# AdaLN block with mLSTM and differential attention branches, gated output projection

A Trainium2 kernel in Tile, and a series of changes to it. Each change is traced through the code, then its result is given.

The kernel normalises and modulates the tokens in four groups of 512, splits the result into high and low float32r parts, and multiplies by weights split the same way, mostly as three products per term. `Program` does not issue instructions at once: `note` records each operation with its lane, an estimated cost, and the set of earlier operations whose cells it conflicts with. `order` then list-schedules the five lanes from these dependencies, and `issue` emits the operations in the resulting order under `tc.manual_schedule()`. Most on-chip data lives in two hand-partitioned arenas, `ar` for split operands and `af` mostly for plain float32, in which offsets such as `MST`, `RAW` and `TMP` are reused by successive phases. PSUM comes from fixed tiles handed out mostly in rotation by `psum`, so correctness rests on the cell tracking and on no phase overwriting data that is still to be read.

## The inputs

The reference program's inputs, by name, type and shape:

~~~text
x: float32 [1, 2048, 1024]
c: float32 [1, 1024]
norm_w: float32 [1, 1024]
w_ada: float32 [1, 1024, 3072]
b_ada: float32 [1, 3072]
w_in: float32 [1, 1024, 9224]
b_i: float32 [1, 4]
b_f: float32 [1, 4]
conv_q_w: float32 [1, 4, 1024]
conv_k_w: float32 [1, 4, 1024]
m_norm_w: float32 [1, 1024]
lambda_q1: float32 [1, 64]
lambda_k1: float32 [1, 64]
lambda_q2: float32 [1, 64]
lambda_k2: float32 [1, 64]
a_norm_w: float32 [1, 128]
rel_bias: float32 [32, 8]
w_out: float32 [1, 2048, 1024]
final_norm_w: float32 [1024]
~~~

## The kernel

This version passes the check below. Parts that the changes do not touch are left out, as marked.

~~~python
import heapq
import numpy as np
import concourse.bass as bass
import concourse.tile as tile
from concourse import mybir
F32 = mybir.dt.float32
F32R = mybir.dt.float32r
AF = mybir.ActivationFunctionType
ALU = mybir.AluOpType
AX = mybir.AxisListType
PSUM = bass.MemoryType.PSUM
DRAM = bass.MemoryType.DRAM
P = 128
S = 2048
D = 1024
NT = S // P
KT = D // P
MH = 4
MD = 256
AH = 8
EPS = 1e-6
BIG = 1e30
C_MQ, C_MK, C_MV, C_MO, C_MZ, C_MI = 0, 1024, 2048, 3072, 4096, 5120
C_AQ = 5128
C_AK, C_AV, C_AZ = C_AQ + 1024, C_AQ + 2048, C_AQ + 3072
def bucket_table():
# ... lines 27 to 30 left out
    b = np.where(n < 16, n, large)
    t = np.zeros((33, 384), np.float32)
    for xx in range(383):
        nn = 255 - xx
        if nn >= 0:
            t[b[nn], xx] = 1.0
        else:
            t[32, xx] = 1.0
    t[32, 383] = 1.0
    return t
NR = 36864
NF = 14888
ATT = 16384
W0 = 28672
MST = 8192
SML = 10272
RAW = 11296
TMP = 13344
def shaped(a, shape):
    if len(shape) == 2:
        return a.rearrange("p (a b) -> p a b", a=shape[0])
    if len(shape) == 3:
        return a.rearrange("p (a b c) -> p a b c", a=shape[0], b=shape[1])
    return a
class Lane:
    def __init__(self, prog, name):
        self.prog, self.name = prog, name
    def __getattr__(self, method):
        def note(*args, **kwargs):
            self.prog.note(self.name, method, args, kwargs)
        return note
class Program:
    LANES = ("tensor", "vector", "scalar", "gpsimd", "sync")
    CELL = {"SB": 32, "PSUM": 512, "DRAM": 512}
    SELF = {"tensor": 0.0, "vector": 130.0, "scalar": 150.0, "gpsimd": 130.0, "sync": 0.0}
    CROSS = {"tensor": 420.0, "vector": 180.0, "scalar": 200.0, "gpsimd": 180.0, "sync": 100.0}
    def __init__(self):
        self.ops = []
        self.wrote, self.read = {}, {}
        self.shift = 0
        for n in self.LANES:
            setattr(self, n, Lane(self, n))
    def cells(self, ap):
        space = str(ap.space).split(".")[-1]
        name = ap.tensor.name
        dims = [(st, n) for st, n in ap.ap if st != 0 and n > 1]
        if space == bass.MemoryType.DRAM:
            if name.startswith(("in_", "out_")):
                return
            unit, base, low, high = self.CELL[space], ap.offset, 0, 0
        else:
            unit = self.CELL[space]
            pitch, parts = ap.ap[0]
            p0, base = divmod(ap.offset, pitch)
            dims = [(st, n) for st, n in ap.ap[1:] if st != 0 and n > 1]
            low, high = p0 // 32, (p0 + parts - 1) // 32
        span = 1
        if dims and dims[-1][0] == 1:
            span = dims.pop()[1]
        starts = [base]
        for st, n in dims:
            if st <= span:
                span += st * (n - 1)
            else:
                starts = [b + st * j for b in starts for j in range(n)]
        for q in range(low, high + 1):
            for b in starts:
                for c in range(b // unit, (b + span - 1) // unit + 1):
                    yield (name, q, c)
    @staticmethod
    def width(ap):
        n = 1
        for d in ap.shape[1:]:
            n *= d
        return n
    def cost(self, lane, method, out, ins, kwargs):
        n = self.width(out)
        if lane == "sync":
            return 530.0
        if lane == "tensor":
            if method == "transpose":
                return 109.0
            if ins[0].dtype == F32R:
                return max(108.0, 3 + n / 2.4)
            return 2 * max(108.0, 3 + n / 1.2)
        if lane == "scalar":
            aps = sum(isinstance(kwargs.get(k), bass.AP) for k in ("scale", "bias", "accum_out"))
            return 100.0 + n / 1.2 + 93.0 * aps
        n = max(n, max((self.width(a) for a in ins), default=0))
        if lane == "gpsimd":
            two = method in ("tensor_tensor",)
            return 160.0 + n * (2.25 if two else 0.9)
        if method in ("tensor_scalar", "tensor_copy") and bass.MemoryType.PSUM not in str(ins[0].space):
            return 130.0 + n * 0.53
        if method == "reciprocal":
            return 70.0 + n * 8
        return 130.0 + n * 1.042
    def note(self, lane, method, args, kwargs):
        rest = list(args)
        out = kwargs["out"] if "out" in kwargs else rest.pop(0)
        rest += [v for n, v in kwargs.items() if n not in ("out", "accum_out")]
        outs = [out] + ([kwargs["accum_out"]] if "accum_out" in kwargs else [])
        ins = [a for a in rest if isinstance(a, bass.AP)]
        k = len(self.ops)
        deps = set()
        rc = {c for a in ins for c in self.cells(a)}
        wc = {c for a in outs for c in self.cells(a)}
        for c in rc:
            if c in self.wrote:
                deps.add(self.wrote[c])
        for c in wc:
            if c in self.wrote:
                deps.add(self.wrote[c])
            deps.update(self.read.get(c, ()))
        for c in rc:
            self.read.setdefault(c, []).append(k)
        for c in wc:
            self.wrote[c] = k
            self.read[c] = []
        deps.discard(k)
        size = 4.0 * self.width(out) * out.shape[0]
        self.ops.append((lane, method, args, kwargs, self.cost(lane, method, out, ins, kwargs),
                         deps, k + self.shift, size))
    def order(self):
        ops = self.ops
        users = [[] for _ in ops]
        left = [len(o[5]) for o in ops]
        for k, o in enumerate(ops):
            for d in o[5]:
                users[d].append(k)
        ready = [0.0] * len(ops)
        self.t0, self.t1 = {}, {}
        soon = {n: [] for n in self.LANES}
        now = {n: [] for n in self.LANES}
        free = {n: 0.0 for n in self.LANES}
        dma = 0.0
        for k, o in enumerate(ops):
            if left[k] == 0:
                heapq.heappush(soon[o[0]], (0.0, k))
        done = []
        while len(done) < len(ops):
            best, lane = None, None
            for n in self.LANES:
                if now[n]:
                    t = free[n]
                elif soon[n]:
                    t = max(free[n], soon[n][0][0])
                else:
                    continue
                if best is None or t < best:
                    best, lane = t, n
            while soon[lane] and soon[lane][0][0] <= best:
                k = heapq.heappop(soon[lane])[1]
                heapq.heappush(now[lane], (ops[k][6], k))
            k = heapq.heappop(now[lane])[1]
            o = ops[k]
            end = best + o[4]
            free[lane] = end
            if lane == "sync":
                dma = max(dma, best + 1300.0) + o[7] / 340.0
                end = dma + 900.0
                self.t1[k] = end
            done.append(k)
            self.t0[k] = best
            for u in users[k]:
                lat = self.SELF[lane] if ops[u][0] == lane and lane != "sync" else self.CROSS[lane]
                ready[u] = max(ready[u], end + lat)
                left[u] -= 1
                if left[u] == 0:
                    heapq.heappush(soon[ops[u][0]], (ready[u], u))
        return done
    def issue(self, nc):
        for k in self.order():
            lane, method, args, kwargs = self.ops[k][:4]
            getattr(getattr(nc, lane), method)(*args, **kwargs)
class K:
    def __init__(self, tc, ins, out):
        self.tc = tc
        self.nc = Program()
        self.i = ins
        self.out = out
    def r(self, off, shape):
        return shaped(self.ar[:, off:off + int(np.prod(shape))], shape)
    def f(self, off, shape, dt=F32, parts=P):
        a = self.af[0:parts, off:off + int(np.prod(shape))]
        return shaped(a if dt is F32 else a.bitcast(dt), shape)
    def split(self, hi, lo, src, scale=1.0, lo_eng=None):
        nc = self.nc
        nc.scalar.activation(hi, src, AF.Copy, scale=scale)
        hf = hi.bitcast(F32)
        if scale == 1.0:
            (lo_eng or nc.vector).tensor_tensor(lo, src, hf, op=ALU.subtract)
        else:
            nc.vector.scalar_tensor_tensor(lo, src, scale, hf, op0=ALU.mult, op1=ALU.subtract)
    def build(self):
        tc, nc = self.tc, self.nc
        with tc.tile_pool(name="cst", bufs=1) as cst, \
             tc.tile_pool(name="ps", bufs=1, space=PSUM) as ps, \
             tc.tile_pool(name="dr", bufs=1, space=DRAM) as dr, \
             tc.manual_schedule():
            self.cst, self.ps, self.dr = cst, ps, dr
            self.scratch()
            self.ar = cst.tile([P, NR], F32R, name="ar")
            self.af = cst.tile([P, NF], F32, name="af")
            self.banks()
            self.constants()
            self.columns()
            self.load_x(0)
            for g in range(4):
                self.adaln(g)
                self.make_h(0, (2 * g, 2 * g + 1))
            self.load_x(1)
            self.make_h(1)
            self.spill_h(0)
            self.spill_h(1)
            self.phase_a(0)
            self.gate_rows(0)
            self.late_constants()
            self.bias_tiles()
            self.out_gate()
            self.load_x(2)
            self.load_x(3)
            self.make_h(2)
            self.make_h(3)
# ... lines 255 to 266 left out
    def scratch(self):
        dr = self.dr
        def d(name, shape):
            return dr.tile(shape, F32, name=name)
# ... lines 271 to 284 left out
    def banks(self):
        ps = self.ps
        self.ring = {
            "S": [ps.tile([P, 1024], F32, name=f"ps_S{j}") for j in range(2)],
            "tr": [ps.tile([P, 512], F32, name="ps_tr")],
            "pv": [ps.tile([P, 512], F32, name="ps_pv")],
            "pj": [ps.tile([P, 512], F32, name=f"ps_pj{j}") for j in range(2)],
        }
        self.ring["mm"] = [t[:, j * 512:(j + 1) * 512] for t in self.ring["S"] for j in range(2)]
        self.ring["hh"] = self.ring["mm"] + self.ring["tr"] + self.ring["pv"]
        self.turn = {t: 0 for t in self.ring}
    def psum(self, tag, name=None):
        r = self.ring[tag]
        self.turn[tag] += 1
        return r[self.turn[tag] % len(r)]
    def constants(self):
        nc, cst = self.nc, self.cst
        from concourse.masks import make_identity
        self.ident = cst.tile([P, P], F32, name="ident")
        make_identity(self.tc.nc, self.ident)
        self.ones = cst.tile([P, P], F32, name="ones")
        nc.gpsimd.memset(self.ones, 1.0)
        self.half = cst.tile([P, 8], F32, name="half")
        nc.gpsimd.memset(self.half, -0.5)
        self.tri = cst.tile([P, P], F32, name="tri")
        nc.gpsimd.affine_select(self.tri, self.ones, pattern=[[1, P]], compare_op=ALU.is_ge,
                                fill=0.0, base=0, channel_multiplier=-1)
        self.hst = cst.tile([P, 3, NT], F32, name="hst")
        self.halo = cst.tile([P, 16, 3], F32, name="halo")
        nc.gpsimd.memset(self.halo, 0.0)
    def late_constants(self):
        nc, cst = self.nc, self.cst
        cw = self.cols[:, 40:104]
        nc.vector.tensor_scalar(cw[:, 0:32], cw[:, 0:32], 1.0 / 64.0, None, op0=ALU.mult)
        self.cw = cw.rearrange("p (j k c) -> p j k c", j=2, k=4)
        self.mnw = self.cols[:, 32:40]
        nc.vector.tensor_scalar(self.mnw, self.mnw, 0.25, None, op0=ALU.mult)
        self.anw = self.cols[:, 104:105]
        nc.vector.tensor_scalar(self.anw, self.anw, 0.4, None, op0=ALU.mult)
        self.bif = cst.tile([P, 8], F32, name="bif")
        nc.sync.dma_start(out=self.bif[:, 0:4], in_=self.i["b_i"][0:1, :].to_broadcast([P, 4]))
        nc.sync.dma_start(out=self.bif[:, 4:8], in_=self.i["b_f"][0:1, :].to_broadcast([P, 4]))
        lq = self.f(MST, [4, 64])
        for j, nm in enumerate(("lambda_q1", "lambda_k1", "lambda_q2", "lambda_k2")):
            nc.sync.dma_start(out=lq[:, j, :], in_=self.i[nm][0:1, :].to_broadcast([P, 64]))
        lt = self.f(MST + 256, [2, 64])
        ls = cst.tile([P, 2], F32, name="ls")
        self.nlam = cst.tile([P, 1], F32, name="nlam")
        for j in range(2):
            nc.vector.tensor_tensor(lt[:, j, :], lq[:, 2 * j, :], lq[:, 2 * j + 1, :], op=ALU.mult)
        nc.vector.tensor_reduce(ls, lt, axis=AX.X, op=ALU.add)
        nc.scalar.activation(ls, ls, AF.Exp)
        nc.vector.tensor_tensor(self.nlam, ls[:, 1:2], ls[:, 0:1], op=ALU.subtract)
        nc.vector.tensor_scalar(self.nlam, self.nlam, -0.2, None, op0=ALU.add)
    def rsqrt(self, dst, src, scale, n, tmp):
        nc = self.nc
        nc.vector.tensor_scalar(tmp, src, scale, EPS, op0=ALU.mult, op1=ALU.add)
        nc.gpsimd.tensor_tensor(dst, tmp, self.half[:, :n], op=ALU.pow)
    def ht(self, slot, lo):
        return self.r(slot * 8192 + lo * 4096, [KT, 512])
    def wring(self, lo):
        return self.r(W0 + lo * 3072, [KT, 3 * P])
    def columns(self):
        nc, cst = self.nc, self.cst
        rows = self.f(RAW, [P], parts=105)
        at = 0
        for src in (self.i["c"][0], self.i["b_ada"][0, 0:2048], self.i["norm_w"][0], self.i["m_norm_w"][0],
                    self.i["conv_q_w"][0].rearrange("k c -> (k c)"),
                    self.i["conv_k_w"][0].rearrange("k c -> (k c)"), self.i["a_norm_w"][0]):
            n = src.shape[0] // P
            nc.sync.dma_start(out=rows[at:at + n, :], in_=src.rearrange("(k p) -> k p", p=P))
            at += n
        pt = self.psum("pj")
        nc.tensor.transpose(pt[:, 0:105], rows, self.ident[0:105, 0:105])
        self.cols = cst.tile([P, 105], F32, name="cols")
        nc.vector.tensor_copy(self.cols, pt[:, 0:105])
        c8 = self.cols[:, 0:8]
        th = cst.tile([P, KT], F32, name="cth")
        nc.scalar.activation(th, c8, AF.Tanh, scale=0.5)
        self.sc = cst.tile([P, KT], F32, name="sc")
        nc.vector.scalar_tensor_tensor(self.sc, th, 1.0, c8, op0=ALU.add, op1=ALU.mult)
        nc.vector.tensor_scalar(self.sc, self.sc, 0.5, None, op0=ALU.mult)
        self.shift = cst.tile([P, KT], F32, name="shift")
        self.gsc = cst.tile([P, KT], F32, name="gsc")
    def adaln(self, g):
        nc = self.nc
        acc = self.f(SML + 512 * (g % 2), [2, 256])
        for s in range(2):
            slab = self.f((0, 2048, MST)[(2 * g + s) % 3], [4, 2, 256])
            rows = self.i["w_ada"][0, s * 512:(s + 1) * 512, :]
            for q in range(2):
                c0 = q * 1024 + g * 256
                nc.sync.dma_start(out=slab[:, :, q, :],
                                  in_=rows[:, c0:c0 + 256].rearrange("(k p) c -> p k c", p=P))
            for j in range(4):
                k = 4 * s + j
                if k == 0:
                    nc.vector.tensor_scalar(acc, slab[:, j], self.sc[:, 0:1], None, op0=ALU.mult)
                else:
                    nc.vector.scalar_tensor_tensor(acc, slab[:, j], self.sc[:, k:k + 1], acc,
                                                   op0=ALU.mult, op1=ALU.add)
        pm = self.psum("pj")
        ks = slice(2 * g, 2 * g + 2)
        for q, dst in ((1, self.gsc), (0, self.shift)):
            for j in range(2):
                nc.tensor.matmul(pm[:, 2 * q + j:2 * q + j + 1], acc[:, q, j * P:(j + 1) * P], self.ones[:, 0:1],
                                 start=True, stop=True)
            nc.vector.tensor_tensor(dst[:, ks], pm[:, 2 * q:2 * q + 2],
                                    self.cols[:, 8 + 8 * q + 2 * g:10 + 8 * q + 2 * g], op=ALU.add)
        nc.vector.scalar_tensor_tensor(self.gsc[:, ks], self.gsc[:, ks], 1.0,
                                       self.cols[:, 24 + 2 * g:26 + 2 * g], op0=ALU.add, op1=ALU.mult)
    def load_x(self, tg):
        nc = self.nc
        x = self.i["x"][0]
        junk = self.f(TMP, [1024]) if tg else self.ring["S"][0]
        ss, tmp, rr = (self.hst[:, q, 4 * tg:4 * tg + 4] for q in range(3))
        for j in range(4):
            t = tg * 4 + j
            xt = self.f(4096 * (1 - tg % 2) + 1024 * j, [1024])
            nc.sync.dma_start(out=xt, in_=x[t * P:(t + 1) * P, :])
            nc.scalar.activation(junk, xt, AF.Square, accum_out=ss[:, j:j + 1])
            self.rsqrt(rr[:, j:j + 1], ss[:, j:j + 1], 1.0 / D, 1, tmp[:, j:j + 1])
            nc.vector.tensor_scalar(xt, xt, rr[:, j:j + 1], None, op0=ALU.mult)
    def make_h(self, tg, ks=range(KT)):
        nc = self.nc
        ybuf = [self.f((TMP if tg == 0 else MST) + 512 * j, [512]) for j in range(3)]
        xt = [self.f(4096 * (1 - tg % 2) + 1024 * j, [1024]) for j in range(4)]
        for k in ks:
            pt = self.psum("hh" if tg == 0 else "pj")
            for j in range(4):
                nc.tensor.transpose(pt[:, j * P:(j + 1) * P], xt[j][:, k * P:(k + 1) * P], self.ident)
            y = ybuf[k % 3]
            nc.scalar.activation(y, pt, AF.Identity, bias=self.shift[:, k:k + 1], scale=self.gsc[:, k:k + 1])
            hi = self.ht(tg % 2, 0)[:, k, :]
            nc.vector.tensor_copy(hi, y)
            eng = nc.vector if k % 2 else nc.gpsimd
            eng.tensor_tensor(self.ht(tg % 2, 1)[:, k, :], y, hi.bitcast(F32), op=ALU.subtract)
    def spill_h(self, tg):
        for lo in range(2):
            self.nc.sync.dma_start(out=self.dH[tg][lo], in_=self.ht(tg % 2, lo).bitcast(F32))
    def load_h(self, half):
        for tg in (2 * half, 2 * half + 1):
            for lo in range(2):
                self.nc.sync.dma_start(out=self.ht(tg % 2, lo).bitcast(F32), in_=self.dH[tg][lo])
    def out_gate(self):
        nc = self.nc
        ga, gb = self.f(4096, [1024]), self.f(5120, [1024])
        for k in range(KT):
            slab = self.f(6144 + 1024 * (k % 2), [1024])
            nc.sync.dma_start(out=slab, in_=self.i["w_ada"][0, k * P:(k + 1) * P, 2048:3072])
            if k == 0:
                nc.vector.tensor_scalar(ga, slab, self.sc[:, 0:1], None, op0=ALU.mult)
            else:
                nc.vector.scalar_tensor_tensor(ga, slab, self.sc[:, k:k + 1], ga, op0=ALU.mult, op1=ALU.add)
        nc.sync.dma_start(out=gb, in_=self.i["b_ada"][0:1, 2048:3072].to_broadcast([P, 1024]))
        for n in range(2):
            pg = self.psum("pv")
            cs = slice(n * 512, (n + 1) * 512)
            nc.tensor.matmul(pg, self.ones, ga[:, cs], start=True, stop=True)
            nc.vector.tensor_tensor(gb[:, cs], pg, gb[:, cs], op=ALU.add)
        nc.sync.dma_start(out=self.dB, in_=gb)
    def gate_rows(self, half):
        nc, cst = self.nc, self.cst
        G = self.r(34816, [KT, 16])
        if half == 0:
            gw = self.f(TMP + 1024, [KT, 8])
            nc.sync.dma_start(out=gw, in_=self.i["w_in"][0, :, C_MI:C_MI + 8].rearrange("(k p) c -> p k c", p=P))
            nc.vector.tensor_copy(G[:, :, 0:8], gw)
            nc.vector.tensor_tensor(G[:, :, 8:16], gw, G[:, :, 0:8].bitcast(F32), op=ALU.subtract)
            self.pre = cst.tile([P, NT, 8], F32, name="pre")
        gr = self.f(TMP, [1024], parts=16)
        for tg in range(2):
            pg = self.psum("tr")
            n = 0
            for k in range(KT):
# ... lines 460 to 463 left out
            nc.vector.tensor_copy(gr[:, tg * 512:(tg + 1) * 512], pg[0:16, :])
        pt = self.psum("tr")
        ptv = pt[:, 0:128].rearrange("p (c g) -> p c g", g=16)
        for c in range(8):
            nc.tensor.transpose(ptv[:, c, :], gr[:, c * P:(c + 1) * P], self.ident[0:16, 0:16])
        pre = self.pre[:, 8 * half:8 * half + 8, :]
        nc.vector.tensor_copy(pre, ptv[:, :, 8:16])
        nc.vector.tensor_tensor(pre, ptv[:, :, 0:8], pre, op=ALU.add)
    def gates(self):
        nc, cst = self.nc, self.cst
        ao = TMP
        def tmp_(n, parts=P):
            nonlocal ao
            a = self.f(ao, [n], parts=parts)
            ao += n
            return a
        pre = self.pre
        nc.vector.tensor_tensor(pre, pre, self.bif.unsqueeze(1).to_broadcast([P, NT, 8]), op=ALU.add)
        def t64(name):
            return cst.tile([P, 64], F32, name=name)
# ... lines 484 to 487 left out
        nc.vector.tensor_copy(w1.rearrange("p (c h) -> p c h", h=4), pre[:, :, 4:8])
        nc.vector.tensor_scalar(w2, w1, -1.0, None, op0=ALU.mult)
        nc.vector.tensor_tensor(w2, w1, w2, op=ALU.max)
        nc.scalar.activation(w2, w2, AF.Exp, scale=-1.0)
        nc.vector.tensor_scalar(w3, w2, 2.0, None, op0=ALU.add)
        nc.vector.reciprocal(w3, w3)
        nc.vector.tensor_tensor(w2, w2, w3, op=ALU.mult)
        nc.vector.tensor_tensor(w3, w2, w2, op=ALU.mult)
        nc.vector.tensor_scalar(w4, w3, 1.0 / 17.0, None, op0=ALU.mult)
        for d in (15.0, 13.0, 11.0, 9.0, 7.0, 5.0, 3.0):
            nc.vector.scalar_tensor_tensor(w4, w4, 1.0 / d, w3, op0=ALU.add, op1=ALU.mult)
        nc.vector.scalar_tensor_tensor(w4, w4, 1.0, w2, op0=ALU.add, op1=ALU.mult)
        nc.vector.tensor_scalar(w1, w1, 0.0, None, op0=ALU.min)
        nc.vector.scalar_tensor_tensor(w1, w4, -2.0, w1, op0=ALU.mult, op1=ALU.add)
        pb = self.psum("pv", "ps_b")
        nc.tensor.matmul(pb[:, 0:64], self.tri, w1, start=True, stop=True)
        nc.vector.tensor_copy(b, pb[:, 0:64])
        nc.vector.tensor_tensor(u, u, b, op=ALU.subtract)
        pr = self.psum("tr", "ps_gr")
        nc.tensor.transpose(pr[0:64, 0:P], u, self.ident)
        nc.tensor.transpose(pr[0:64, P:2 * P], b, self.ident)
        cm, cu = tmp_(P, 64), tmp_(P, 64)
        nc.vector.tensor_copy(cu, pr[0:64, 0:P])
        nc.vector.tensor_tensor_scan(cm, cu, cu, -3.0e38, op0=ALU.max, op1=ALU.max)
        bl = cst.tile([64, 1], F32, name="bl")
        nc.vector.tensor_copy(bl, pr[0:64, 2 * P - 1:2 * P])
        p1 = self.psum("pv", "ps_r1")
        nc.tensor.transpose(p1[0:1, 0:64], cm[:, P - 1:P], self.ident[0:64, 0:64])
        nc.tensor.transpose(p1[0:1, 64:128], bl, self.ident[0:64, 0:64])
        rows = tmp_(256, 1).rearrange("p (a b) -> p a b", a=4)
        nc.vector.tensor_copy(rows[:, 0:2, :], p1[0:1, 0:128].rearrange("p (a b) -> p a b", a=2))
        nc.gpsimd.memset(rows[:, 2, :], 0.0)
        r4 = rows.rearrange("p a (c h) -> p a c h", h=4)
        mn = tmp_(64, 1).rearrange("p (a b) -> p a b", a=4)
        for h in range(4):
            nc.vector.tensor_tensor_scan(mn[:, h, :], r4[:, 0, :, h], r4[:, 1, :, h], 0.0,
                                         op0=ALU.max, op1=ALU.add)
            nc.vector.tensor_copy(r4[:, 2, 1:16, h], mn[:, h, 0:15])
        nc.vector.tensor_tensor(rows[:, 3, :], rows[:, 0, :], rows[:, 2, :], op=ALU.max)
        p2 = self.psum("tr", "ps_r2")
        nc.tensor.transpose(p2[0:64, 0:1], rows[:, 2, :], self.ident[0:1, 0:1])
        mp = cst.tile([64, 1], F32, name="mp")
        nc.vector.tensor_copy(mp, p2[0:64, 0:1])
        nc.vector.tensor_scalar(cm, cm, mp, None, op0=ALU.max)
        nc.sync.dma_start(out=self.dM, in_=cm)
        p3 = self.psum("pv", "ps_r3")
        nc.tensor.transpose(p3[:, 0:64], cm, self.ident[0:64, 0:64])
        nc.tensor.matmul(p3[:, 64:192], self.ones[0:1, :], rows[:, 2:4, :], start=True, stop=True)
        mall = tmp_(192)
        nc.vector.tensor_copy(mall, p3[:, 0:192])
# ... lines 538 to 540 left out
        nc.vector.tensor_tensor(self.g_iw, mprev, M, op=ALU.subtract)
        nc.vector.tensor_tensor(self.g_fl, b, M, op=ALU.add)
        nc.vector.tensor_tensor(self.g_ws, u, ML, op=ALU.subtract)
        nc.vector.tensor_tensor(self.g_dc, mprev, ML, op=ALU.subtract)
        nc.scalar.activation(self.g_iw, self.g_iw, AF.Exp)
        nc.scalar.activation(self.g_fl, self.g_fl, AF.Exp, scale=-1.0)
        nc.scalar.activation(self.g_ws, self.g_ws, AF.Exp)
        nc.scalar.activation(self.g_dc, self.g_dc, AF.Exp)
    def load_w(self, c0, slot, ncol=P):
        nc = self.nc
        w = self.i["w_in"][0]
        for j in range(ncol // P):
            raw = self.f(RAW + (self.nw % 2) * 1024, [KT, P])
            self.nw += 1
            cs = slice((slot + j) * P, (slot + j + 1) * P)
            hi, lo = self.wring(0)[:, :, cs], self.wring(1)[:, :, cs]
            nc.sync.dma_start(out=raw, in_=w[:, c0 + j * P:c0 + (j + 1) * P].rearrange("(k p) c -> p k c", p=P))
            nc.scalar.activation(hi, raw, AF.Copy)
            nc.gpsimd.tensor_tensor(lo, raw, hi.bitcast(F32), op=ALU.subtract)
        cs = slice(slot * P, slot * P + ncol)
        return self.wring(0)[:, :, cs], self.wring(1)[:, :, cs]
    def proj_c(self, w, slot, name):
        nc = self.nc
        hi, lo = w
        pj = self.psum("pj", name)
        h0, h1 = self.ht(slot, 0), self.ht(slot, 1)
        for k in range(KT):
            nc.tensor.matmul(pj, hi[:, k, :], h0[:, k, :], start=(k == 0), stop=False)
            nc.tensor.matmul(pj, hi[:, k, :], h1[:, k, :], start=False, stop=False)
            nc.tensor.matmul(pj, lo[:, k, :], h0[:, k, :], start=False, stop=(k == KT - 1))
        return pj
    def proj_t(self, w, slot, j2, name):
        nc = self.nc
        hi, lo = w
        pj = self.psum("pj", name)
        h0, h1 = self.ht(slot, 0), self.ht(slot, 1)
        for j in range(2):
            ts = slice((2 * j2 + j) * P, (2 * j2 + j + 1) * P)
            o = pj[:, j * 256:(j + 1) * 256]
            for k in range(KT):
                nc.tensor.matmul(o, h0[:, k, ts], hi[:, k, :], start=(k == 0), stop=False)
                nc.tensor.matmul(o, h0[:, k, ts], lo[:, k, :], start=False, stop=False)
                nc.tensor.matmul(o, h1[:, k, ts], hi[:, k, :], start=False, stop=(k == KT - 1))
        return pj
    def phase_a(self, half):
        nc = self.nc
        if half == 0:
            self.nw, self.wa, self.wc = 0, 0, 2
        tgs = (2 * half, 2 * half + 1)
        st = 0
        def stage():
            nonlocal st
            st += 1
            o = MST + (st % 2) * 1024
            return self.f(o, [512], F32R), self.f(o + 512, [512], F32R)
        def head_qk(c0, slot, dst, scale, nm):
            w = self.load_w(c0, slot)
            for tg in tgs:
                pj = self.proj_c(w, tg % 2, f"ps_a{nm}_{tg}")
                hi, lo = stage()
                self.split(hi, lo, pj, scale)
                ts = slice(tg * 512, (tg + 1) * 512)
                nc.sync.dma_start(out=dst[0][:, ts], in_=hi.bitcast(F32))
                nc.sync.dma_start(out=dst[1][:, ts], in_=lo.bitcast(F32))
        def head_z(h, slot):
            w = self.load_w(C_AZ + P * h, slot)
            for tg in tgs:
                pj = self.proj_c(w, tg % 2, f"ps_az{h}_{tg}")
                hi, lo = stage()
                th, zg = hi.bitcast(F32), lo.bitcast(F32)
                nc.scalar.activation(th, pj, AF.Tanh, scale=0.5)
                nc.vector.scalar_tensor_tensor(zg, th, 1.0, pj, op0=ALU.add, op1=ALU.mult)
                nc.sync.dma_start(out=self.dZ[h][:, tg * 512:(tg + 1) * 512], in_=zg)
        a, c = self.wa, self.wc
        for pr in range(AH // 2):
# ... lines 616 to 621 left out
            for tg in tgs:
                for j2 in range(2):
                    pj = self.proj_t(w, tg % 2, j2, f"ps_av{pr}_{tg}_{j2}")
                    hi, lo = stage()
                    self.split(hi, lo, pj)
                    t0 = tg * 512 + j2 * 256
                    for s, buf in ((0, hi), (1, lo)):
                        bv = buf.bitcast(F32).rearrange("p (j h e) -> p j h e", j=2, h=2)
                        for hh in range(2):
# ... lines 631 to 637 left out
    def bias_tiles(self):
        nc, cst = self.nc, self.cst
        rb = cst.tile([33, AH], F32, name="rb")
        nc.gpsimd.memset(rb, BIG)
        rl = cst.tile([32, AH], F32, name="rl")
# ... lines 643 to 656 left out
    def attention(self, half):
# ... lines 658 to 666 left out
        T = self.f(SML, [256])
# ... lines 668 to 671 left out
        NS = 4
        if half == 0:
            self.nwb = 0
            self.at_small = (
                [cst.tile([P, 4], F32, name=f"mn{j}") for j in range(NS)],
                [cst.tile([P, 1], F32, name=f"nm{j}") for j in range(NS)],
                [cst.tile([P, 2, 2], F32, name=f"Z{j}") for j in range(NS)],
                [cst.tile([P, 2], F32, name=f"rZ{j}") for j in range(NS)],
                [cst.tile([P, 6], F32, name=f"ss{j}") for j in range(2)])
# ... lines 681 to 683 left out
        for h in range(AH):
# ... lines 685 to 692 left out
            for pi in range(4 * half, 4 * half + 4):
# ... lines 694 to 702 left out
                for bq in range(2):
# ... lines 704 to 711 left out
                    Z = Zt[sid]
# ... lines 713 to 793 left out
        def stage():
            nonlocal nb
            nb += 1
            return bufs[nb % 2]
# ... lines 798 to 817 left out
        def value(hm, slot):
            w = self.load_w(C_MV + 256 * hm, slot, 256)
            for tg in range(2):
                for j2 in range(2):
                    pj = self.proj_t(w, tg, j2, "")
                    out = stage()[1]
                    nc.scalar.activation(out, pj, AF.Copy)
                    nc.sync.dma_start(
                        out=self.dMV[2 * half + tg][j2 * 256:(j2 + 1) * 256, hm, :]
                        .rearrange("(j p) e -> p j e", p=P),
                        in_=out.rearrange("p (j e) -> p j e", j=2))
# ... lines 829 to 854 left out
    def mlstm(self):
        nc, cst = self.nc, self.cst
        o = 0
        def alloc(*shape):
            nonlocal o
            a = self.f(o, list(shape))
            o += int(np.prod(shape))
            return a
# ... lines 863 to 874 left out
        sm = [cst.tile([P, 8, 4], F32, name=f"sm{j}") for j in range(2)]
        bst = cst.tile([P, 4, 6], F32, name="bst")
        mv = cst.tile([P, 4, 2], F32, name="mvt")
# ... lines 878 to 950 left out
    def out_proj(self):
# ... lines 952 to 959 left out
        def wo(k, lo):
            return self.r(((k + 8) % 16) * 2048 + lo * 1024, [1024])
# ... lines 962 to 969 left out
        fs = [cst.tile([P, 3], F32, name=f"fs{j}") for j in range(2)]
# ... lines 971 to 993 left out
_INS = ["x", "c", "norm_w", "w_ada", "b_ada", "w_in", "b_i", "b_f", "conv_q_w", "conv_k_w",
        "m_norm_w", "lambda_q1", "lambda_k1", "lambda_q2", "lambda_k2", "a_norm_w",
        "rel_bias", "w_out", "final_norm_w"]
def kernel(**inputs):
# ... lines 998 to 1003 left out
    for name, a in given.items():
        arrays[f"in_{name}_dram"] = a
        aps[name] = nc.dram_tensor(f"in_{name}_dram", a.shape, mybir.dt.from_np(a.dtype),
                                   kind="ExternalInput").ap()
    out = nc.dram_tensor("out_0_dram", (S, D), F32, kind="ExternalOutput").ap()
# ... lines 1009 to 1013 left out
~~~

## The check

Each version is built for the chip and then run in the instruction-level simulator with its race detector on. The run must end, and the outputs must be finite and agree with the reference within bounds. A version can fail by a data race (a PSUM bank conflict among them), a semaphore race, a deadlock, NaN or inf, wrong values, a read of memory that it has not written, or a refusal by the build. The simulator fills memory that was never written with NaN and refuses most reads of bytes that still belong to an earlier tile. Tile gives a tile its slot at its first write; tiles of one tag take their slots in the order in which the code first writes them, while other ready work may be reordered; a deadlock over slots is found when the kernel is built.

## Change 1, to the kernel above

~~~diff
--- before.py
+++ after.py
@@ -400,17 +400,17 @@
         ss, tmp, rr = (self.hst[:, q, 4 * tg:4 * tg + 4] for q in range(3))
         for j in range(4):
             t = tg * 4 + j
-            xt = self.f(4096 * (1 - tg % 2) + 1024 * j, [1024])
+            xt = self.f((0 if tg == 1 else 4096) + 1024 * j, [1024])
             nc.sync.dma_start(out=xt, in_=x[t * P:(t + 1) * P, :])
             nc.scalar.activation(junk, xt, AF.Square, accum_out=ss[:, j:j + 1])
             self.rsqrt(rr[:, j:j + 1], ss[:, j:j + 1], 1.0 / D, 1, tmp[:, j:j + 1])
             nc.vector.tensor_scalar(xt, xt, rr[:, j:j + 1], None, op0=ALU.mult)
     def make_h(self, tg, ks=range(KT)):
         nc = self.nc
-        ybuf = [self.f((TMP if tg == 0 else MST) + 512 * j, [512]) for j in range(3)]
-        xt = [self.f(4096 * (1 - tg % 2) + 1024 * j, [1024]) for j in range(4)]
+        ybuf = [self.f((TMP if tg < 2 else 0) + 512 * j, [512]) for j in range(3)]
+        xt = [self.f((0 if tg == 1 else 4096) + 1024 * j, [1024]) for j in range(4)]
         for k in ks:
-            pt = self.psum("hh" if tg == 0 else "pj")
+            pt = self.psum("hh")
             for j in range(4):
                 nc.tensor.transpose(pt[:, j * P:(j + 1) * P], xt[j][:, k * P:(k + 1) * P], self.ident)
             y = ybuf[k % 3]
~~~

The change places the x tiles of every group but group 1 at 4096, moves `ybuf` to `TMP` for the first two groups and to 0 for the others, and draws all `make_h` PSUM from the `hh` ring. Two things are to be checked: whether `ybuf` at its new offsets overlaps no data still needed, and whether each group's `xt` rows stay intact from `load_x` until its `make_h`.

`ybuf` spans 3 × 512 = 1536 elements. At `TMP` it covers 13344 to 14879, inside `NF = 14888`; the `junk` of `load_x(1)` lies there too, but it is only written. At 0 it covers 0 to 1535 for groups 2 and 3. In the kernel above, `load_x(3)` already overwrites 0 to 4095 before `make_h(2)`, so nothing older there is needed, and the new x tiles begin at 4096. The first place holds.

For `tg` 2 and 3 the offset is the same: `(0 if tg == 1 else 4096) + 1024 * j`. `build` records `self.load_x(2)`, `self.load_x(3)`, `self.make_h(2)`, `self.make_h(3)`. Through the shared cells, `note` places the four transfers of `load_x(3)` after the scaling done by `load_x(2)`, and the transposes of `make_h(2)` after the scaling done by `load_x(3)`.

So rows 1536 to 2047 replace rows 1024 to 1535 before any transpose reads the latter. `make_h(2)` builds the activations of tokens 1024 to 1535 from the wrong tokens.

Verdict: it gives wrong values.

Result: the version gave wrong values.

~~~text
output 0 (1, 2048, 1024): relative error 7.749e-01 (under 2e-2 is asked for); farthest at (0, 1152, 984): -206.0533447265625 for 186.5445556640625
~~~

## Change 2, to the kernel above

~~~diff
--- before.py
+++ after.py
@@ -67,7 +67,7 @@
     def __init__(self):
         self.ops = []
         self.wrote, self.read = {}, {}
-        self.shift = 0
+        self.hold = None
         for n in self.LANES:
             setattr(self, n, Lane(self, n))
     def cells(self, ap):
@@ -83,7 +83,7 @@
             pitch, parts = ap.ap[0]
             p0, base = divmod(ap.offset, pitch)
             dims = [(st, n) for st, n in ap.ap[1:] if st != 0 and n > 1]
-            low, high = p0 // 32, (p0 + parts - 1) // 32
+            low, high = p0 // 8, (p0 + parts - 1) // 8
         span = 1
         if dims and dims[-1][0] == 1:
             span = dims.pop()[1]
@@ -148,9 +148,11 @@
             self.wrote[c] = k
             self.read[c] = []
         deps.discard(k)
+        if self.hold is not None:
+            deps.add(self.hold)
         size = 4.0 * self.width(out) * out.shape[0]
         self.ops.append((lane, method, args, kwargs, self.cost(lane, method, out, ins, kwargs),
-                         deps, k + self.shift, size))
+                         deps, k, size))
     def order(self):
         ops = self.ops
         users = [[] for _ in ops]
@@ -238,7 +240,9 @@
             self.load_x(0)
             for g in range(4):
                 self.adaln(g)
+                at = len(nc.ops) - 1
                 self.make_h(0, (2 * g, 2 * g + 1))
+            nc.hold = at
             self.load_x(1)
             self.make_h(1)
             self.spill_h(0)
~~~

The change tracks on-chip dependencies in blocks of 8 partitions instead of 32, drops `Program.shift`, and makes every operation recorded after the group 0 work depend on the last `adaln` operation through `hold`. Two things are to be checked: whether the finer blocks in `cells` still order every pair of conflicting accesses, and whether the `hold` edges always point backwards so that `order` can place every operation.

A cell is `(name, q, c)`, with `q` running from `p0 // 8` to `(p0 + parts - 1) // 8`. Two accesses that share an element share its partition p, so both yield q = p // 8, and both yield the same column unit c. What disappears are edges between disjoint partitions: the writes of `rows` start at 0, 8, 24, 32, 40, 72 and 104, each in blocks of its own, and the transpose over 105 partitions covers blocks 0 to 13 and so depends on all of them. The Trainium skill's PSUM page says a starting matmul clears bits over a 32-partition quadrant; the printed PSUM outputs begin at partition 0, so those in one bank share block 0. Real conflicts stay ordered.

`at = len(nc.ops) - 1` is the index of an operation already recorded; its final value belongs to `adaln(3)`. `nc.hold = at` follows the loop, so every held operation has k > `at`. All edges point to smaller indices and no cycle exists. `deps` is a set, so `left` counts `at` once and `users` releases it once. `order` reaches every operation.

Verdict: it passes the check.

Result: the version passed the check.

## Change 3, on top of change 2

~~~diff
--- before.py
+++ after.py
@@ -350,18 +350,20 @@
         return self.r(W0 + lo * 3072, [KT, 3 * P])
     def columns(self):
         nc, cst = self.nc, self.cst
-        rows = self.f(RAW, [P], parts=105)
-        at = 0
-        for src in (self.i["c"][0], self.i["b_ada"][0, 0:2048], self.i["norm_w"][0], self.i["m_norm_w"][0],
-                    self.i["conv_q_w"][0].rearrange("k c -> (k c)"),
-                    self.i["conv_k_w"][0].rearrange("k c -> (k c)"), self.i["a_norm_w"][0]):
-            n = src.shape[0] // P
-            nc.sync.dma_start(out=rows[at:at + n, :], in_=src.rearrange("(k p) -> k p", p=P))
-            at += n
-        pt = self.psum("pj")
-        nc.tensor.transpose(pt[:, 0:105], rows, self.ident[0:105, 0:105])
-        self.cols = cst.tile([P, 105], F32, name="cols")
-        nc.vector.tensor_copy(self.cols, pt[:, 0:105])
+        self.cols = cst.tile([P, 169], F32, name="cols")
+        i = self.i
+        sets = (((0, i["c"][0]), (32, i["b_ada"][0, 0:2048]), (64, i["norm_w"][0]), (96, i["m_norm_w"][0])),
+                ((0, i["conv_q_w"][0].rearrange("k c -> (k c)")), (32, i["conv_k_w"][0].rearrange("k c -> (k c)")),
+                 (64, i["a_norm_w"][0])))
+        for n, (vecs, parts) in enumerate(zip(sets, (104, 65))):
+            rows = self.f(RAW + n * P, [P], parts=parts)
+            if n == 0:
+                nc.gpsimd.memset(rows, 0.0)
+            for at, src in vecs:
+                nc.sync.dma_start(out=rows[at:at + src.shape[0] // P, :], in_=src.rearrange("(k p) -> k p", p=P))
+            pt = self.psum("pj")
+            nc.tensor.transpose(pt[:, 0:parts], rows, self.ident[0:parts, 0:parts])
+            nc.vector.tensor_copy(self.cols[:, 104 * n:104 * n + parts], pt[:, 0:parts])
         c8 = self.cols[:, 0:8]
         th = cst.tile([P, KT], F32, name="cth")
         nc.scalar.activation(th, c8, AF.Tanh, scale=0.5)
@@ -394,9 +396,9 @@
                 nc.tensor.matmul(pm[:, 2 * q + j:2 * q + j + 1], acc[:, q, j * P:(j + 1) * P], self.ones[:, 0:1],
                                  start=True, stop=True)
             nc.vector.tensor_tensor(dst[:, ks], pm[:, 2 * q:2 * q + 2],
-                                    self.cols[:, 8 + 8 * q + 2 * g:10 + 8 * q + 2 * g], op=ALU.add)
+                                    self.cols[:, 32 + 8 * q + 2 * g:34 + 8 * q + 2 * g], op=ALU.add)
         nc.vector.scalar_tensor_tensor(self.gsc[:, ks], self.gsc[:, ks], 1.0,
-                                       self.cols[:, 24 + 2 * g:26 + 2 * g], op0=ALU.add, op1=ALU.mult)
+                                       self.cols[:, 64 + 2 * g:66 + 2 * g], op0=ALU.add, op1=ALU.mult)
     def load_x(self, tg):
         nc = self.nc
         x = self.i["x"][0]
~~~

The change loads the parameter vectors into two row blocks at 32-partition offsets, transposes each, and widens `self.cols` to 169 columns, with new offsets in `adaln`. Two things are to be checked: whether every partition of `rows` that each transpose reads has been written, and whether every reader of `self.cols`, `late_constants` included, takes its vector from the columns where `columns` now puts it.

The first block has 104 partitions, all zeroed by `nc.gpsimd.memset(rows, 0.0)`; the transfers then fill 0 to 7, 32 to 47, 64 to 71 and 96 to 103, and shared cells order them after the memset. The second block has 65 partitions and no memset, but 32 rows at 0, 32 at 32 and one at 64 cover it exactly. Both transposes read only written partitions.

The copies put `c` at columns 0 to 7, `b_ada` at 32 to 47, `norm_w` at 64 to 71, `m_norm_w` at 96 to 103, `conv_q_w` at 104 to 135, `conv_k_w` at 136 to 167 and `a_norm_w` at 168. `adaln` reads 32, 40 and 64 plus `2 * g`, which matches.

`late_constants` is untouched. `cw = self.cols[:, 40:104]` now spans the second half of `b_ada`, zero padding, `norm_w` and `m_norm_w`, and no convolution weight. `self.mnw = self.cols[:, 32:40]` is the shift half of `b_ada`, and `self.cols[:, 104:105]` is the first `conv_q_w` column in place of `a_norm_w`. The convolution and both norm weights are finite but wrong.

Verdict: it gives wrong values.

Result: the version gave wrong values.

~~~text
output 0 (1, 2048, 1024): relative error 1.409e+00 (under 2e-2 is asked for); farthest at (0, 114, 984): -123.099609375 for 287.6559753417969
~~~

## Change 4, on top of change 2

~~~diff
--- before.py
+++ after.py
@@ -83,7 +83,7 @@
             pitch, parts = ap.ap[0]
             p0, base = divmod(ap.offset, pitch)
             dims = [(st, n) for st, n in ap.ap[1:] if st != 0 and n > 1]
-            low, high = p0 // 8, (p0 + parts - 1) // 8
+            low, high = p0 // 32, (p0 + parts - 1) // 32
         span = 1
         if dims and dims[-1][0] == 1:
             span = dims.pop()[1]
@@ -318,12 +318,12 @@
         nc.gpsimd.memset(self.halo, 0.0)
     def late_constants(self):
         nc, cst = self.nc, self.cst
-        cw = self.cols[:, 40:104]
+        cw = self.cols[:, 104:168]
         nc.vector.tensor_scalar(cw[:, 0:32], cw[:, 0:32], 1.0 / 64.0, None, op0=ALU.mult)
         self.cw = cw.rearrange("p (j k c) -> p j k c", j=2, k=4)
-        self.mnw = self.cols[:, 32:40]
+        self.mnw = self.cols[:, 96:104]
         nc.vector.tensor_scalar(self.mnw, self.mnw, 0.25, None, op0=ALU.mult)
-        self.anw = self.cols[:, 104:105]
+        self.anw = self.cols[:, 168:169]
         nc.vector.tensor_scalar(self.anw, self.anw, 0.4, None, op0=ALU.mult)
         self.bif = cst.tile([P, 8], F32, name="bif")
         nc.sync.dma_start(out=self.bif[:, 0:4], in_=self.i["b_i"][0:1, :].to_broadcast([P, 4]))
@@ -350,18 +350,20 @@
         return self.r(W0 + lo * 3072, [KT, 3 * P])
     def columns(self):
         nc, cst = self.nc, self.cst
-        rows = self.f(RAW, [P], parts=105)
-        at = 0
-        for src in (self.i["c"][0], self.i["b_ada"][0, 0:2048], self.i["norm_w"][0], self.i["m_norm_w"][0],
-                    self.i["conv_q_w"][0].rearrange("k c -> (k c)"),
-                    self.i["conv_k_w"][0].rearrange("k c -> (k c)"), self.i["a_norm_w"][0]):
-            n = src.shape[0] // P
-            nc.sync.dma_start(out=rows[at:at + n, :], in_=src.rearrange("(k p) -> k p", p=P))
-            at += n
-        pt = self.psum("pj")
-        nc.tensor.transpose(pt[:, 0:105], rows, self.ident[0:105, 0:105])
-        self.cols = cst.tile([P, 105], F32, name="cols")
-        nc.vector.tensor_copy(self.cols, pt[:, 0:105])
+        self.cols = cst.tile([P, 169], F32, name="cols")
+        i = self.i
+        sets = (((0, i["c"][0]), (32, i["b_ada"][0, 0:2048]), (64, i["norm_w"][0]), (96, i["m_norm_w"][0])),
+                ((0, i["conv_q_w"][0].rearrange("k c -> (k c)")), (32, i["conv_k_w"][0].rearrange("k c -> (k c)")),
+                 (64, i["a_norm_w"][0])))
+        for n, (vecs, parts) in enumerate(zip(sets, (104, 65))):
+            rows = self.f(RAW + n * P, [P], parts=parts)
+            if n == 0:
+                nc.gpsimd.memset(rows, 0.0)
+            for at, src in vecs:
+                nc.sync.dma_start(out=rows[at:at + src.shape[0] // P, :], in_=src.rearrange("(k p) -> k p", p=P))
+            pt = self.psum("pj")
+            nc.tensor.transpose(pt[:, 0:parts], rows, self.ident[0:parts, 0:parts])
+            nc.vector.tensor_copy(self.cols[:, 104 * n:104 * n + parts], pt[:, 0:parts])
         c8 = self.cols[:, 0:8]
         th = cst.tile([P, KT], F32, name="cth")
         nc.scalar.activation(th, c8, AF.Tanh, scale=0.5)
@@ -394,9 +396,9 @@
                 nc.tensor.matmul(pm[:, 2 * q + j:2 * q + j + 1], acc[:, q, j * P:(j + 1) * P], self.ones[:, 0:1],
                                  start=True, stop=True)
             nc.vector.tensor_tensor(dst[:, ks], pm[:, 2 * q:2 * q + 2],
-                                    self.cols[:, 8 + 8 * q + 2 * g:10 + 8 * q + 2 * g], op=ALU.add)
+                                    self.cols[:, 32 + 8 * q + 2 * g:34 + 8 * q + 2 * g], op=ALU.add)
         nc.vector.scalar_tensor_tensor(self.gsc[:, ks], self.gsc[:, ks], 1.0,
-                                       self.cols[:, 24 + 2 * g:26 + 2 * g], op0=ALU.add, op1=ALU.mult)
+                                       self.cols[:, 64 + 2 * g:66 + 2 * g], op0=ALU.add, op1=ALU.mult)
     def load_x(self, tg):
         nc = self.nc
         x = self.i["x"][0]
@@ -404,7 +406,7 @@
         ss, tmp, rr = (self.hst[:, q, 4 * tg:4 * tg + 4] for q in range(3))
         for j in range(4):
             t = tg * 4 + j
-            xt = self.f(4096 * (1 - tg % 2) + 1024 * j, [1024])
+            xt = self.f((0 if tg == 1 else 4096) + 1024 * j, [1024])
             nc.sync.dma_start(out=xt, in_=x[t * P:(t + 1) * P, :])
             nc.scalar.activation(junk, xt, AF.Square, accum_out=ss[:, j:j + 1])
             self.rsqrt(rr[:, j:j + 1], ss[:, j:j + 1], 1.0 / D, 1, tmp[:, j:j + 1])
@@ -420,8 +422,11 @@
             y = ybuf[k % 3]
             nc.scalar.activation(y, pt, AF.Identity, bias=self.shift[:, k:k + 1], scale=self.gsc[:, k:k + 1])
             hi = self.ht(tg % 2, 0)[:, k, :]
-            nc.vector.tensor_copy(hi, y)
-            eng = nc.vector if k % 2 else nc.gpsimd
+            if tg == 0:
+                nc.scalar.activation(hi, y, AF.Copy)
+            else:
+                nc.vector.tensor_copy(hi, y)
+            eng = nc.vector if k % 2 and tg else nc.gpsimd
             eng.tensor_tensor(self.ht(tg % 2, 1)[:, k, :], y, hi.bitcast(F32), op=ALU.subtract)
     def spill_h(self, tg):
         for lo in range(2):
@@ -558,7 +563,9 @@
             self.nw += 1
             cs = slice((slot + j) * P, (slot + j + 1) * P)
             hi, lo = self.wring(0)[:, :, cs], self.wring(1)[:, :, cs]
+            hold, nc.hold = nc.hold, (nc.hold if self.nw > 2 else None)
             nc.sync.dma_start(out=raw, in_=w[:, c0 + j * P:c0 + (j + 1) * P].rearrange("(k p) c -> p k c", p=P))
+            nc.hold = hold
             nc.scalar.activation(hi, raw, AF.Copy)
             nc.gpsimd.tensor_tensor(lo, raw, hi.bitcast(F32), op=ALU.subtract)
         cs = slice(slot * P, slot * P + ncol)
~~~

The change restores 32-partition dependency blocks, lays `self.cols` out anew, moves `load_x` tiles, shifts group 0 `make_h` work to other engines, and exempts the first two `load_w` transfers from `hold`. Two things are to be checked: whether for every group `make_h` reads `xt` where `load_x` left that group's rows, and whether the exempted `raw` loads stay ordered after earlier uses of the `RAW` area.

In `load_x` the offset becomes `(0 if tg == 1 else 4096) + 1024 * j`: groups 0, 2 and 3 go to 4096 and group 1 to 0. `make_h` keeps `4096 * (1 - tg % 2) + 1024 * j`: groups 0 and 2 at 4096, groups 1 and 3 at 0. `build` records `load_x(2)`, `load_x(3)`, `make_h(2)`, `make_h(3)`, and shared cells keep the two loads in that order before `make_h(2)`. Rows 1536 to 2047 therefore replace rows 1024 to 1535 at 4096, and `make_h(2)` transposes them. `make_h(3)` transposes 0 to 4095, where `load_x(3)` wrote nothing. Groups 2 and 3 both get other data than their own.

`self.nw += 1` precedes the test, so the transfers with `nw` 1 and 2 are exempt; they fill `RAW` to `RAW + 1023` and `RAW + 1024` to `RAW + 2047`. The `rows` blocks take `RAW` to `RAW + 255`, and `note` still makes the first transfer depend on the transposes that read them. `acc` ends at 11295 and `junk` starts at 13344, outside both. That place holds, but the activations of tokens 1024 to 2047 are wrong.

Verdict: it gives wrong values.

Result: the version gave wrong values.

~~~text
output 0 (1, 2048, 1024): relative error 9.991e-01 (under 2e-2 is asked for); farthest at (0, 1841, 908): -268.4214782714844 for 163.64804077148438
~~~
